# A change to a kernel

A Trainium2 kernel in raw Bass. Each change is traced through the code before it is run; then its result is given, and at the end why.

## The inputs

From the reference program:

~~~python
D_MODEL = 1024
BATCH = 1
SEQ = 512
DEPTH = 2
CTX_LEN = 256
GRID_W = 64
HEAD_DIM = 64
ROPE_PAIRS = HEAD_DIM // 4
ROPE_BASE = 10000.0
EPS = 1e-6
N_MOD = 6
NA_HEADS = 4
NA_WIN_ROWS = 8
NA_WIN_COLS = 16
NA_QBLK_W = 16
NA_KBAND_W = 32
DIFF_HEADS = 4
DIFF_QK_DIM = HEAD_DIM
DIFF_V_DIM = 2 * HEAD_DIM
DENSE_QBLOCK = 128
SWA_HEADS = 4
SWA_KV_HEADS = 2
SWA_GROUP = SWA_HEADS // SWA_KV_HEADS
SWA_WINDOW = 128
SWA_BLOCK = 128
N_BRANCH = 3
Q_NA = NA_HEADS * HEAD_DIM
Q_DIFF = DIFF_HEADS * 2 * DIFF_QK_DIM
Q_SWA = SWA_HEADS * HEAD_DIM
K_NA = NA_HEADS * HEAD_DIM
K_DIFF = DIFF_HEADS * 2 * DIFF_QK_DIM
K_SWA = SWA_KV_HEADS * HEAD_DIM
V_NA = NA_HEADS * HEAD_DIM
V_DIFF = DIFF_HEADS * DIFF_V_DIM
V_SWA = SWA_KV_HEADS * HEAD_DIM
O_NA = V_NA
O_DIFF = V_DIFF
O_SWA = SWA_HEADS * HEAD_DIM
Q_W = Q_NA + Q_DIFF + Q_SWA
K_W = K_NA + K_DIFF + K_SWA
KV_W = K_W + V_NA + V_DIFF + V_SWA
GATE_W = N_BRANCH * D_MODEL
IN_W = Q_W + KV_W + GATE_W
N_EXPERTS = 16
EC_CAPACITY = 2
def setup_inputs(seed: int = 0) -> dict:
    key = jax.random.key(seed)
    ks = jax.random.split(key, 22)
    D = D_MODEL
    def nrm(k, shape, s):
        return jax.random.normal(k, shape, jnp.float32) * s
    return {
        "x": nrm(ks[0], (BATCH, SEQ, D), 1.0),
        "c": nrm(ks[1], (BATCH, D), 1.0),
        "ctx": nrm(ks[2], (BATCH, CTX_LEN, D), 1.0),
        "c_ctx": nrm(ks[3], (D,), 1.0),
        "w_mod": nrm(ks[4], (DEPTH, D, N_MOD * D), 0.5 * D ** -0.5),
        "b_mod": nrm(ks[5], (DEPTH, N_MOD * D), 0.01),
        "norm1_g": 1.0 + nrm(ks[6], (DEPTH, D), 0.01),
        "w_in": nrm(ks[7], (DEPTH, D, IN_W), D ** -0.5),
        "na_rpb": nrm(ks[8], (DEPTH, NA_HEADS, 2 * NA_WIN_ROWS - 1, 2 * NA_WIN_COLS - 1), 0.1),
        "diff_lambda": nrm(ks[9], (DEPTH, 4, DIFF_QK_DIM), 0.1),
        "diff_subln_g": 1.0 + nrm(ks[10], (DEPTH, DIFF_V_DIM), 0.01),
        "swa_sink": nrm(ks[11], (DEPTH, SWA_HEADS), 0.5),
        "w_branch_na": nrm(ks[12], (DEPTH, O_NA, D), O_NA ** -0.5),
        "w_branch_diff": nrm(ks[13], (DEPTH, O_DIFF, D), O_DIFF ** -0.5),
        "w_branch_swa": nrm(ks[14], (DEPTH, O_SWA, D), O_SWA ** -0.5),
        "w_out": nrm(ks[15], (DEPTH, D, D), D ** -0.5),
        "norm2_g": 1.0 + nrm(ks[16], (DEPTH, D), 0.01),
        "w_router": nrm(ks[17], (DEPTH, D, N_EXPERTS), D ** -0.5),
        "w_expert_gate": nrm(ks[18], (DEPTH, N_EXPERTS, D, EXPERT_FF), D ** -0.5),
        "w_expert_up": nrm(ks[19], (DEPTH, N_EXPERTS, D, EXPERT_FF), D ** -0.5),
        "w_expert_down": nrm(ks[20], (DEPTH, N_EXPERTS, EXPERT_FF, D), EXPERT_FF ** -0.5),
        "final_g": 1.0 + nrm(ks[21], (D,), 0.01),
    }
def setup_inputs(seed=0):
    import zlib
    import numpy as np
    out = dict(_drawn_inputs(seed))
    spreads = {}
    factors = {'b_mod': 4.301,
     'norm1_g': 8.0,
     'na_rpb': 8.0,
     'diff_lambda': 6.9,
     'diff_subln_g': 8.0,
     'swa_sink': 8.0,
     'norm2_g': 7.622,
     'final_g': 5.479}
    for name, (base, spread) in spreads.items():
        noise = np.random.default_rng([zlib.crc32(name.encode()), seed]).standard_normal(out[name].shape)
        drawn = base * np.exp(spread * noise) if base else spread * noise
        out[name] = __import__('jax').numpy.asarray(drawn.astype(out[name].dtype))
    for name, factor in factors.items():
        out[name] = (out[name] * factor).astype(out[name].dtype)
    return out
~~~

## The kernel

This version passes the check below. Parts that the changes do not touch are left out, as marked.

~~~python
import math
from contextlib import ExitStack
import numpy as np
import concourse.bass as bass
from concourse import mybir
D = 1024
KD = D // 128
NC_, NL = 256, 512
NT = NC_ + NL
DEPTH = 2
# ... lines 11 to 16 stand in the diff
SCALE = 64 ** -0.5
EPS = 1e-6
FF_HALF = 512
MOD_SLOTS, QK_SLOTS, V_SLOTS, MERGE_SLOTS, OUT_SLOTS, MOE_SLOTS = 24, 8, 4, 16, 4, 12 * NE
QK0 = MOD_SLOTS
V0 = QK0 + QK_SLOTS
MERGE0 = V0 + V_SLOTS
OUT0 = MERGE0 + MERGE_SLOTS
MOE0 = OUT0 + OUT_SLOTS
LAYER_SLOTS = MOE0 + MOE_SLOTS
TOTAL_SLOTS = DEPTH * LAYER_SLOTS
O_BMOD, O_G1, O_G2, O_SUBG, O_LAM, O_SINK, O_WR = 0, 48, 56, 64, 192, 448, 452
# ... lines 29 to 34 stand in the diff
def unit_list():
    units = []
    for h in range(4):
        units.append(("na", h // 2, 8 + h // 2, 64 * h, 64 * h, h, None))
    for h in range(4):
        units.append(("diff", 2 + h, 10 + h, 256 + 128 * h, 256 + 128 * h, None, None))
    for j in range(2):
        for kv in range(2):
            head = 2 * kv + j
# ... lines 44 to 50 stand in the diff
    UNITS = unit_list()
    MAPS = [(u, half) for u in range(N_UNITS) for half in ((0, 1) if UNITS[u][0] == "diff" else (None,))]
    FIRST_MAP = [min(n for n, (v, _) in enumerate(MAPS) if v == u) for u in range(N_UNITS)]
# ... lines 54 to 72 stand in the diff
        mod = sb("mod", [128, 48, 2])
        amp = sb("amp", [128, 2, KD, 2])
# ... lines 75 to 82 stand in the diff
        sink8, ssq, rms4, rr4, zero_col = tiny[:, 68:72], tiny[:, 72:76], tiny[:, 76:80], tiny[:, 80:84], tiny[:, 84:85]
        def carve(at, *dims):
            n = int(np.prod(dims))
            assert at + n <= ARENA, (at, n)
            flat = arena[:, at:at + n]
            if len(dims) == 2:
                flat = flat.rearrange("p (a b) -> p a b", a=dims[0])
            return flat, at + n
# ... lines 91 to 95 left out
        o_tok, _ = carve(a_o, D)
        rope, a1 = carve(a_p, 2, NL)
        rot, a1 = carve(a1, NL)
        col_mask, _ = carve(a1, GRID_W)
        sq, a1 = carve(0, 2, NT)
        rstd, a1 = carve(a1, NT)
        xr, a1 = carve(a1, 2, NT)
        c_pad, a1 = carve(a1, KD, 32)
# ... lines 104 to 112 stand in the diff
        work_e, a1 = carve(a1, NT)
        pos_e, a1 = carve(a1, NT)
        mask_e, a1 = carve(a1, NT)
        zero_e, a1 = carve(a1, NT)
        best, a1 = carve(a1, 8)
        ex_t, a1 = carve(a1, 6, NE)
        red_t, a1 = carve(a1, 2, 6)
        aff_t, a1 = carve(a1, 6, NE)
        pos_t, a_s = carve(a1, 6, NE + 4)
        sel, a1 = carve(a_s, 4, 128)
        selw, a1 = carve(a1, 4, 128)
        selc, a1 = carve(a1, 2, 128)
        selcw, a1 = carve(a1, 2, 128)
        selw_t, a1 = carve(a1, NL)
        selcw_t, a1 = carve(a1, NC_)
        xs, a1 = carve(a1, KD, 128)
        xsc, a1 = carve(a1, KD, 128)
        silu, a1 = carve(0, 2, NT)
        hid, a1 = carve(a1, 2, NT)
        hid_t, a1 = carve(a1, 2, NT)
        y_pair, a1 = carve(a1, D)
        y_ctx, a1 = carve(a1, D)
        PS = [ctx.enter_context(nc.psum_tensor(f"PS{i}", [128, 1024], f32)) for i in range(4)]
        rpb_scr = [nc.dram_tensor(f"rpb_scr{L}", (60, 64, 128), f32, kind="Internal").ap() for L in range(DEPTH)]
        x_scr = nc.dram_tensor("x_scr", (128, KD, NT), f32, kind="Internal").ap()
        slot_loaded, slot_done = [sem(f"slot_loaded{s}") for s in range(RING)], sem("slot_done")
        consts_in, x_in_s, x_saved, out_done = sem("consts_in"), sem("x_in_s"), sem("x_saved"), sem("out_done")
        pad_zeroed = sem("pad_zeroed")
        small_in_s, rpb_in_s, rpb_out, bias_in, rope_in_s, x_back = (
            sems("small_in"), sems("rpb_in"), sems("rpb_out"), sems("bias_in"), sems("rope_in"), sems("x_back"))
        c_zeroed, c_ready, mod_ev, mod_tr, mod_done = (
            sems("c_zeroed"), sems("c_ready"), sems("mod_ev"), sems("mod_tr"), sems("mod_done"))
        NORMS = 2 * DEPTH + 1
        sq_done, sum_done, rms_done, xr_done, h_done = (
            sem("sq_done"), sem("sum_done"), sem("rms_done"), sem("xr_done"), sem("h_done"))
        consts_set = sem("consts_set")
        lam_in, lam_exp = sems("lam_in"), sems("lam_exp")
        qk_ev, rope_done, v_mm, v_ev, bias_done = (
            sems("qk_ev"), sems("rope_done"), sems("v_mm"), sems("v_ev"), sems("bias_done"))
        BLOCKS_BEFORE, n = {}, 0
        for L in range(DEPTH):
            for name, tokens in (("c", 0 if L == DEPTH - 1 else NC_), ("l", NL)):
                BLOCKS_BEFORE[L, name] = n
                n += tokens // 128
        q_staged, s_mm, max_done, exp_done, mix_done, pt_mm, pt_ev = (
            sem("q_staged"), sem("s_mm"), sem("max_done"), sem("exp_done"),
            sem("mix_done"), sem("pt_mm"), sem("pt_ev"))
# ... lines 160 to 167 stand in the diff
        ht_mm, ht_ev = sems("ht_mm"), sems("ht_ev")
        sel_done, selc_done, gat_mm, gat_ev, gatc_mm, gatc_ev, st_mm, st_ev = (
            sem("sel_done"), sem("selc_done"), sem("gat_mm"), sem("gat_ev"), sem("gatc_mm"),
            sem("gatc_ev"), sem("st_mm"), sem("st_ev"))
        selw_done, y_zeroed = sem("selw_done"), sems("y_zeroed")
        g_ev, hid_done, hidt_mm, hidt_ev, d_ev, dc_ev, cb_mm, cb_ev, cbc_mm, cbc_ev = (
            sem("g_ev"), sem("hid_done"), sem("hidt_mm"), sem("hidt_ev"), sem("d_ev"), sem("dc_ev"),
# ... lines 175 to 180 stand in the diff
            def done(self, ins):
                self.count += 1
                ins.then_inc(self.s, 1)
                self.engine.wait_ge(self.s, self.count + self.extra)
# ... lines 185 to 189 left out
        def finished(L, slots):
            return RING + L * LAYER_SLOTS + slots
        def pieces(last):
            return [(NC_, NT, 0)] if last else [(0, 512, 0), (512, NT, 512)]
        def segments(last):
            return [(0, NC_, NT, 0)] if last else [(1, 0, NC_, 0), (0, NC_, NT, NC_)]
# ... lines 196 to 199 left out
        block = ctx.enter_context(nc.Block())
        @block.sync
        def _(sp):
            rows = stream.rearrange("s p n -> p s n")
            def load(t, s, rotation):
                sp.wait_ge(slot_done, rotation * RING + s + 1)
                sp.dma_start(ring[:, s:s + 1, :], rows[:, bass.ds(t, 1), :]).then_inc(slot_loaded[s], 16)
            with sp.Fori(0, TOTAL_SLOTS // RING) as i:
                for s in range(RING):
# ... lines 209 to 212 left out
            sp.dma_start(out, h_fm[:, :, NC_:NT]).then_inc(out_done, 16)
            sp.wait_ge(out_done, 16)
        @block.gpsimd
        def _(pool):
            pool.dma_start(x_fm, x_in).then_inc(x_in_s, 16)
            pool.dma_start(glob[:, :], global_in).then_inc(consts_in, 16)
            for L in range(DEPTH):
                last = L == DEPTH - 1
                if L:
                    x_final(pool, L - 1)
                    pool.dma_start(x_scr, x_fm).then_inc(x_saved, 16)
# ... lines 224 to 233 left out
                for h in range(4):
                    for half in range(2):
                        first = (15 * h + 1 - half) * 64 * 128 + GRID_W - 1
                        shifted = bass.AP(rpb_scr[L].tensor, first, [[127, 64], [64 * 128, 14], [1, 64]])
                        dst = bias[64 * half:64 * half + 64, h, :].rearrange("p (r c) -> p r c", c=64)
                        pool.dma_start(dst, shifted).then_inc(bias_in[L], 16)
                def stage_queries(key, first, trips):
                    with pool.Fori(0, trips) as turn:
                        b = turn + BLOCKS_BEFORE[key]
                        for n, (u, _) in enumerate(MAPS):
# ... lines 244 to 246 left out
                                             qk[half:half + 64, UNITS[u][1], bass.ds(turn * 128 + first, 128)]
                                             ).then_inc(q_staged, 1)
                pool.wait_ge(qk_ev[L], N_Q + N_K)
                pool.wait_ge(rope_done[L], len(ROPE_BLOCKS))
# ... lines 251 to 260 stand in the diff
                n = L * LAYER_SLOTS + t
                pe.wait_ge(slot_loaded[n % RING], (rotations + n // RING + 1) * 16)
                return ring[:, n % RING, :]
            def norm_sums(n, last):
                for k in range(KD):
                    pe.wait_ge(sq_done, n * KD + k + 1)
                    for lo, hi, c in pieces(last):
# ... lines 268 to 278 stand in the diff
                    b = turn + BLOCKS_BEFORE[key]
                    def scores(n):
                        pe.wait_ge(q_staged, b * N_MAPS + n + 1)
                        pe.wait_ge(exp_done, b * N_MAPS + n + 1)
                        for lo in range(0, n_keys, 512):
                            hi = min(lo + 512, n_keys)
                            m = pe.matmul(PS[n % 2][:, lo:hi], q_pad[:, n % 2, :], qk[:, UNITS[MAPS[n][0]][2], lo:hi],
                                          start=True, stop=True)
                        m.then_inc(s_mm, 1)
                    def transposes(u):
# ... lines 289 to 293 left out
                        if u == 0:
                            pe.wait_ge(ot_ev, b + 1)
# ... lines 296 to 299 left out
                    def values(u):
                        kind, qb, kb_, vc, oc, br, sk = UNITS[u]
# ... lines 302 to 315 left out
                        if n - 3 in LAST_MAP:
                            values(LAST_MAP.index(n - 3))
                    pe.wait_ge(o_norm, b + 1)
                    for k in range(KD):
# ... lines 320 to 339 stand in the diff
                    for s in range(4):
                        w = take(L, t + s, 8 * turn) if p == 0 else ring[:, (L * LAYER_SLOTS + t + s) % RING, :]
                        for kk in range(2):
                            k = 2 * s + kk
                            row = w[:, 1024 * kk:1024 * kk + 1024]
                            n_t, width, src, at = ((2, 512, lhs, 0), (4, 256, lhs_c, 512))[p]
                            for g in range(n_t):
                                m = pe.matmul(PS[tile][128 // n_t * g:128 // n_t * (g + 1), at:at + width],
                                              src(k), row[:, width * g:width * (g + 1)],
                                              start=(k == 0), stop=(k == KD - 1))
# ... lines 350 to 355 stand in the diff
            pe.sem_inc(ot_mm, 1)
            pe.sem_inc(st_mm, 1)
            pe.wait_ge(consts_in, 16)
            pe.wait_ge(consts_set, 1)
            for L in range(DEPTH):
# ... lines 361 to 364 left out
                for r in range(3):
                    if r:
                        pe.wait_ge(mod_ev[L], r)
                    for k in range(KD):
                        w = take(L, KD * r + k)
# ... lines 370 to 372 left out
                        m.then_inc(slot_done, 1)
# ... lines 374 to 381 left out
                for s in range(QK_SLOTS):
                    if s >= 2:
                        pe.wait_ge(qk_ev[L], 2 * s - 2)
                    w = take(L, QK0 + s)
                    for j in (2 * s, 2 * s + 1):
                        if j < N_Q + N_K:
                            m = product(j % 4, w[:, 1024 * (j % 2):1024 * (j % 2) + 1024], h_fm, last and j < N_Q)
                    m.then_inc(slot_done, 1)
                wv = [take(L, V0 + s) for s in range(V_SLOTS)]
                pe.wait_ge(qk_ev[L], N_Q + N_K)
                for nb in range(NT // 128):
                    if nb >= 4:
                        pe.wait_ge(v_ev[L], nb - 3)
                    for k in range(KD):
                        for c in range(2):
                            m = pe.matmul(PS[nb % 4][:, 512 * c:512 * c + 448], h_fm[:, k, 128 * nb:128 * nb + 128],
# ... lines 398 to 401 left out
                    else:
                        m.then_inc(slot_done, V_SLOTS)
                pe.wait_ge(v_ev[L], NT // 128)
                pe.wait_ge(rope_done[L], len(ROPE_BLOCKS))
                if ctx_too:
                    heads((L, "c"), NC_ // 128, NC_)
# ... lines 408 to 424 stand in the diff
                pe.wait_ge(h_done, (2 * L + 2) * KD)
                for k in range(KD):
                    for lo, hi, c in pieces(last):
                        m = pe.matmul(PS[0][0:NE, c:c + hi - lo], small[:, O_WR + NE * k:O_WR + NE * k + NE],
                                      h2_fm[:, k, lo:hi], start=(k == 0), stop=(k == KD - 1))
# ... lines 430 to 452 left out
                def gather(p):
                    pe.wait_ge(sel_done, L * ROUNDS + p + 1)
                    for k in range(KD):
                        for nb in range(4):
                            m = pe.matmul(PS[2][:, 128 * k:128 * k + 128], h_tok[:, 2 + nb, 128 * k:128 * k + 128],
                                          sel[:, nb, :], start=(nb == 0), stop=(nb == 3))
                    m.then_inc(gat_mm, 1)
                def gather_context(p):
                    pe.wait_ge(selc_done, p + 1)
                    for k in range(KD):
                        for nb in range(2):
                            m = pe.matmul(PS[0][:, 128 * k:128 * k + 128], h_tok[:, nb, 128 * k:128 * k + 128],
# ... lines 465 to 474 left out
                def combine_context(p):
                    for c in range(4):
                        pe.wait_ge(cbc_ev, p * 4 + c + 1)
                        for k in (2 * c, 2 * c + 1):
                            at = 512 * (c % 2) + 256 * (k % 2)
                            m = pe.matmul(PS[3][:, at:at + 256], y_ctx[:, 128 * k:128 * k + 128], selcw_t,
                                          start=True, stop=True)
                        m.then_inc(cbc_mm, 1)
                    pe.wait_ge(cbc_ev, p * 4 + 4 + 2)
                gather(0)
                if ctx_too:
                    gather_context(0)
                    pe.wait_ge(gatc_ev, 1)
                pe.wait_ge(gat_ev, L * ROUNDS + 1)
                pe.wait_ge(y_zeroed[L], 1)
                with pe.Fori(0, NE // 4) as turn:
                    i = turn + L * (NE // 4)
                    for pair in range(2):
                        pr = i * 2 + pair
                        p = turn * 2 + pair
                        t = MOE0 + 24 * pair
# ... lines 496 to 563 left out
        def _(act):
            chain = Chain(act, act_chain)
            def norm(n, last, x_ready, gains, shifts, dst):
                x_ready()
                lo = NC_ if last else 0
                for k in range(KD):
                    if k >= 2:
                        act.wait_ge(sum_done, n * KD + k - 1)
                    act.activation(sq[:, k % 2, lo:NT], x_fm[:, k, lo:NT], ACT.Square).then_inc(sq_done, 1)
# ... lines 573 to 579 left out
                for k in range(KD):
                    act.wait_ge(xr_done, n * KD + k + 1)
                    for m_i, (v, a, b, c) in enumerate(segments(last)):
                        ins = act.activation(dst[:, k, a:b], xr[:, k % 2, a:b], ACT.Identity,
                                             bias=shifts(k, v), scale=gains(k, v))
                    ins.then_inc(h_done, 1)
            def modulation(L):
                for r in range(3):
                    act.wait_ge(slot_done, finished(L, KD * (r + 1)))
                    if r:
                        act.wait_ge(mod_tr[L], r)
                    act.activation(mod_row, PS[0][:, 0:512], ACT.Copy).then_inc(mod_ev[L], 1)
            def heads(key, first, trips, n_keys):
                L = key[0]
                latent = key[1] == "l"
                with act.Fori(0, trips) as turn:
                    b = turn + BLOCKS_BEFORE[key]
                    chain.enter(turn, 4)
                    def exps(n):
                        kind, qb, kb, vc, oc, br, sk = UNITS[MAPS[n][0]]
# ... lines 600 to 602 left out
                        if kind == "diff" or not latent:
                            before = MAPS[(n - 4) % N_MAPS][0] + 1 + (N_UNITS if n >= 4 else 0)
                            act.wait_ge(pt_mm, b * N_UNITS + before)
                            if sk is not None:
# ... lines 607 to 609 left out
                        else:
                            if sk is not None:
                                act.activation(tiny[:, t8 + 6:t8 + 7], sink8[:, sk:sk + 1], ACT.Exp, bias=nm, scale=SCALE)
                            act.activation(probs[:, n % 4, NC_:NT], probs[:, n % 4, NC_:NT], ACT.Exp, bias=nm,
                                           scale=SCALE, accum_out=tiny[:, t8 + 4:t8 + 5])
                            act.activation(probs[:, n % 4, 0:NC_], PS[n % 2][:, 0:NC_], ACT.Exp, bias=nm,
                                           scale=SCALE, accum_out=tiny[:, t8 + 5:t8 + 6]).then_inc(exp_done, 1)
                    def evacuate(u):
                        act.wait_ge(pt_mm, b * N_UNITS + u + 1 + N_UNITS)
                        act.wait_ge(o_mm, b * N_UNITS + u + 1)
                        act.activation(probs_t[:, u % 2, 0:n_keys], PS[2][:, 0:n_keys], ACT.Copy).then_inc(pt_ev, 1)
# ... lines 621 to 626 left out
                    for h in range(4):
                        chain.done(act.activation(junk[:, :], o_tok[:, 256 + 128 * h:384 + 128 * h], ACT.Square,
                                                  accum_out=ssq[:, h:h + 1]))
                    act.activation(rms4, ssq, ACT.Sqrt, bias=eps_col, scale=1.0 / 128).then_inc(sub_rms, 1)
                    act.wait_ge(ot_mm, b + 2)
# ... lines 632 to 645 stand in the diff
            act.sem_inc(d_ev, 1)
            act.wait_ge(consts_in, 16)
            act.wait_ge(consts_set, 1)
            for L in range(DEPTH):
# ... lines 650 to 660 left out
                norm(2 * L, False, x_ready_1, lambda k, v: amp[:, 0, k, v:v + 1], lambda k, v: mod[:, k, v:v + 1], h_fm)
# ... lines 662 to 664 left out
                for j in range(N_Q + N_K):
                    act.wait_ge(slot_done, finished(L, QK0 + j // 2 + 1))
                    lo = NC_ if last and j < N_Q else 0
                    act.activation(qk[:, j, lo:NT], PS[j % 4][:, 0:NT - lo], ACT.Copy).then_inc(qk_ev[L], 1)
                if L:
                    act.wait_ge(x_saved, 16)
# ... lines 671 to 681 stand in the diff
                     lambda k, v: mod[:, 24 + k, v:v + 1], h2_fm)
                lo = NC_ if last else 0
                act.wait_ge(lg_mm[L], 1)
                act.activation(logit_e[0:NE, lo:NT], PS[0][0:NE, 0:NT - lo], ACT.Copy).then_inc(lg_ev[L], 1)
                act.wait_ge(ex_in[L], 1)
                act.activation(ex_t[:, nb0:6, :], ex_t[:, nb0:6, :], ACT.Exp).then_inc(ex_out[L], 1)
                for n, nb in enumerate(range(nb0, 6)):
                    act.wait_ge(ht_mm[L], n + 1)
                    act.activation(h_tok[:, nb, :], PS[n % 2][:, :], ACT.Copy).then_inc(ht_ev[L], 1)
                wide = NT if ctx_too else NL
                def gathered(p):
                    act.wait_ge(gat_mm, L * ROUNDS + p + 1)
                    act.activation(xs.rearrange("p k s -> p (k s)"), PS[2][:, :], ACT.Copy).then_inc(gat_ev, 1)
                def gathered_context(p):
                    act.wait_ge(gatc_mm, p + 1)
                    act.activation(xsc.rearrange("p k s -> p (k s)"), PS[0][:, :], ACT.Copy).then_inc(gatc_ev, 1)
# ... lines 698 to 700 left out
                with act.Fori(0, NE // 4) as turn:
                    i = turn + L * (NE // 4)
                    for pair in range(2):
                        pr = i * 2 + pair
                        base = finished(L, MOE0 + 24 * pair)
                        for par in range(2):
                            act.wait_ge(slot_done, turn * 48 + base + 8 * par + 4)
# ... lines 708 to 711 left out
                        for par in range(2):
                            act.wait_ge(hidt_mm, pr * 2 + par + 1)
                            act.activation(hid_t[:, par, 0:wide], PS[3][:, 0:wide], ACT.Copy).then_inc(hidt_ev, 1)
                            act.wait_ge(slot_done, turn * 48 + base + 16 + 4 * par + 4)
                            for half in range(2):
                                ins = act.activation(y_pair[64 * par:64 * par + 64, 512 * half:512 * half + 512],
                                                     PS[0 if par else 2][64 * half:64 * half + 64, 0:512], ACT.Copy)
                            ins.then_inc(d_ev, 1)
# ... lines 720 to 723 left out
        def _(dve):
            chain = Chain(dve, dve_chain)
            done = chain.done
            def norm(n, last, x_ready):
                lo = NC_ if last else 0
# ... lines 729 to 738 left out
            def modulation(L):
                dve.wait_ge(small_in_s[L], 16)
                for r in range(3):
                    dve.wait_ge(mod_tr[L], r + 1)
                    cols = PS[1][:, 0:512].rearrange("p (c g v) -> p g c v", c=4, g=4)[:, :, :, 0:2]
                    dst = mod[:, 16 * r:16 * r + 16, :].rearrange("p (g c) v -> p g c v", g=4)
# ... lines 745 to 748 left out
                for n, off in ((0, O_G1), (1, O_G2)):
                    g = small[:, off:off + KD].unsqueeze(2).broadcast_to((128, KD, 2))
                    ins = dve.scalar_tensor_tensor(out=amp[:, n, :, :], in0=mod[:, 8 + 24 * n:16 + 24 * n, :],
# ... lines 752 to 754 left out
                ins.then_inc(mod_done[L], 1)
            def lambdas(L):
# ... lines 757 to 764 left out
                dve.tensor_scalar(g, g, 1.0 - init, None, ALU.mult).then_inc(lam_in[L], 1)
                dve.wait_ge(lam_exp[L], 1)
                dve.tensor_scalar(neg_lam, lam_b, lam_a, -init, ALU.subtract, ALU.add).then_inc(bias_done[L], 1)
            def heads(key, trips, n_keys):
# ... lines 769 to 773 left out
                with dve.Fori(0, trips) as turn:
                    b = turn + BLOCKS_BEFORE[key]
                    chain.enter(turn, steps + 1)
                    def maxima(n):
                        kind, qb, kb, vc, oc, br, sk = UNITS[MAPS[n][0]]
# ... lines 779 to 791 left out
                        if sk is not None:
                            done(dve.tensor_scalar(mx0, mx0, both, sink8[:, sk:sk + 1], ALU.max, ALU.max))
                            dve.tensor_scalar(nm, mx0, -SCALE, None, ALU.mult).then_inc(max_done, 1)
                        else:
                            dve.tensor_scalar(nm, mx0, both, -SCALE, ALU.max, ALU.mult).then_inc(max_done, 1)
# ... lines 797 to 808 left out
                    def outputs(u):
                        kind, qb, kb, vc, oc, br, sk = UNITS[u]
# ... lines 811 to 816 left out
                        if kind == "diff":
                            done(dve.reciprocal(rs, s0))
                        else:
                            if latent and sk is not None:
                                done(dve.tensor_scalar(s0, s0, s1, s2, ALU.add, ALU.add))
                            elif latent:
                                done(dve.tensor_scalar(s0, s0, s1, None, ALU.add))
                            elif sk is not None:
                                done(dve.tensor_scalar(s0, s0, s2, None, ALU.add))
                            done(dve.reciprocal(rs, s0))
                        dve.tensor_scalar(o_tok[:, oc:oc + w], PS[3][:, 512 * (u % 2):512 * (u % 2) + w], rs, None, ALU.mult
# ... lines 828 to 836 left out
                    done(dve.reciprocal(rr4, rms4))
                    dve.wait_ge(o_ev, b * N_UNITS + N_UNITS + 2)
                    for h in range(4):
                        o = o_tok[:, 256 + 128 * h:384 + 128 * h]
                        ins = dve.scalar_tensor_tensor(out=o, in0=o, scalar=rr4[:, h:h + 1],
                                                       in1=small[:, O_SUBG:O_SUBG + 128], op0=ALU.mult, op1=ALU.mult)
                    ins.then_inc(o_norm, 1)
                    if chain.count - chain.start != chain.step:
                        raise AssertionError((key, chain.count - chain.start, chain.step))
# ... lines 846 to 863 stand in the diff
            dve.sem_inc(dc_ev, 1)
            dve.memset(ones[:, :], 1.0)
            dve.memset(q_pad[:, :, :], 0.0)
            dve.memset(zero_col, 0.0)
            dve.memset(eps_col, EPS).then_inc(consts_set, 1)
            dve.wait_ge(consts_in, 16)
            for L in range(DEPTH):
# ... lines 871 to 873 left out
                lo = NC_ if last else 0
# ... lines 875 to 883 left out
                for n, j in enumerate(ROPE_BLOCKS):
# ... lines 885 to 887 left out
                    v = qk[:, j, NC_:NT]
                    done(dve.stream_shuffle(rot, v, [(c + 16) % 32 for c in range(32)]))
                    dve.tensor_tensor(v, v, rope[:, 0, :], ALU.mult)
                    done(dve.tensor_tensor(rot, rot, rope[:, 1, :], ALU.mult))
                    dve.tensor_tensor(v, v, rot, ALU.add).then_inc(rope_done[L], 1)
                for nb in range(NT // 128):
                    if nb < NT // 128 - 1:
                        dve.wait_ge(v_mm[L], nb + 1)
                    else:
                        dve.wait_ge(slot_done, finished(L, V0 + V_SLOTS))
# ... lines 898 to 901 left out
                done(dve.scalar_tensor_tensor(out=table, in0=table, scalar=1.0 / SCALE,
                                              in1=col_mask.unsqueeze(1).broadcast_to((128, 56, GRID_W)),
                                              op0=ALU.mult, op1=ALU.add))
                if ctx_too:
                    heads((L, "c"), NC_ // 128, NC_)
# ... lines 907 to 922 stand in the diff
                                                       op0=ALU.mult, op1=ALU.add)
                    ins.then_inc(out_ev[L], 1)
                dve.wait_ge(out_ev[L], KD)
                norm(2 * L + 1, last, lambda: None)
# ... lines 927 to 929 left out
                done(dve.tensor_reduce(red_t[:, 0, nb0:6], logits, AX, ALU.max))
                dve.tensor_tensor(ex_t[:, nb0:6, :], logits, red_t[:, 0, nb0:6].unsqueeze(2).broadcast_to((128, nb_n, NE)),
                                  ALU.subtract).then_inc(ex_in[L], 1)
                dve.wait_ge(ex_out[L], 1)
                done(dve.tensor_reduce(red_t[:, 1, nb0:6], ex_t[:, nb0:6, :], AX, ALU.add))
                done(dve.reciprocal(red_t[:, 0, nb0:6], red_t[:, 1, nb0:6]))
                dve.tensor_tensor(aff_t[:, nb0:6, :], ex_t[:, nb0:6, :],
                                  red_t[:, 0, nb0:6].unsqueeze(2).broadcast_to((128, nb_n, NE)), ALU.mult
                                  ).then_inc(aff_done[L], 1)
                done(dve.memset(zero_e[0:NE, :], 0.0))
                dve.wait_ge(at_mm[L], 1)
                dve.tensor_copy(aff_e[0:NE, lo:NT], PS[2][0:NE, lo:NT])
                done(dve.tensor_copy(work_e[0:NE, lo:NT], PS[2][0:NE, lo:NT]))
                for v, a, b, c in segments(last):
                    work = work_e[0:NE, a:b]
                    for _ in range((CAP_C if v else CAP_L) // 8):
                        done(dve.max(best[0:NE, :], work))
                        done(dve.match_replace(work, best[0:NE, :], work, -1.0))
                done(dve.tensor_tensor(mask_e[0:NE, lo:NT], work_e[0:NE, lo:NT], aff_e[0:NE, lo:NT], ALU.not_equal))
# ... lines 949 to 959 left out
                def pick(dst, pos, tokens, first, n_experts, cap):
                    shape = (128, tokens[1] - tokens[0], n_experts, cap)
                    at = pos[:, tokens[0]:tokens[1], bass.ds(first, n_experts)].unsqueeze(3).broadcast_to(shape)
                    slot = iota[:, 0:cap].unsqueeze(1).unsqueeze(1).broadcast_to(shape)
                    return dve.tensor_tensor(dst.rearrange("p n (e s) -> p n e s", s=cap), at, slot, ALU.is_equal)
                def weigh(dst, tokens, first, n_experts, cap):
                    shape = (128, tokens[1] - tokens[0], n_experts, cap)
# ... lines 967 to 977 left out
                def combined_context(p):
                    for c in range(4):
                        dve.wait_ge(cbc_mm, p * 4 + c + 1)
                        for k in (2 * c, 2 * c + 1):
                            at = 512 * (c % 2) + 256 * (k % 2)
                            ins = dve.scalar_tensor_tensor(out=x_fm[:, k, 0:NC_], in0=PS[3][:, at:at + 256],
                                                           scalar=mod[:, 40 + k, 1:2], in1=x_fm[:, k, 0:NC_],
                                                           op0=ALU.mult, op1=ALU.add)
                        ins.then_inc(cbc_ev, 1)
# ... lines 987 to 993 left out
                with dve.Fori(0, NE // 4) as turn:
                    i = turn + L * (NE // 4)
                    chain.enter(turn, 3 if ctx_too else 2)
                    for pair in range(2):
# ... lines 998 to 1011 left out
                        for par in range(2):
                            dve.wait_ge(g_ev, pr * 2 + par + 1)
                            dve.wait_ge(slot_done, turn * 48 + base + 8 * par + 8)
# ... lines 1015 to 1024 left out
                        if ctx_too:
                            for par in range(2):
                                q = 2 * pair + par
                                dve.wait_ge(slot_done, turn * 48 + base + 16 + 4 * par + 4)
                                for g in range(4):
                                    ins = dve.tensor_copy(y_ctx[32 * q:32 * q + 32, 256 * g:256 * g + 256],
                                                          PS[0 if par else 2][32 * g:32 * g + 32, 512:768])
                                ins.then_inc(dc_ev, 1)
# ... lines 1033 to 1055 left out
def layer_stream(l, a):
# ... lines 1057 to 1074 left out
    gate, up, down = (a[n][l].reshape(NE, 4, 2, 128, D).transpose(0, 1, 3, 2, 4).reshape(NE, 4, 128, SLOT)
# ... lines 1076 to 1082 left out
def kernel(**inputs):
# ... lines 1084 to 1090 left out
    x_fm = tokens.T.reshape(KD, 128, NT).transpose(1, 0, 2)
# ... lines 1092 to 1111 left out
~~~

## The check

Each version is built for the chip and then run in the instruction-level simulator with its race detector on. The run must end, and the outputs must be finite and agree with the reference within bounds. A version can fail by a data race, a semaphore race, a deadlock, NaN or inf, wrong values, a read of memory that it has not written, or a refusal by the build. The simulator fills memory that was never written with NaN and refuses most reads of bytes that still belong to an earlier tile. The race detector takes semaphore waits and drains, with what follows from them, as order. Queue order serves between TensorE's matmuls and transposes, except in the row-tile case below; on another engine it does not order a compute instruction's write after an earlier compute instruction's read, whatever the distance. It also counts as data races, when nothing orders them, two engines on one PSUM bank and 32-partition quadrant, reads included; two matmuls from different row tiles of one tiling mode into one bank and quadrant; and two Pool instructions in which different Q7 cores both read or both write the same 16 partitions, the cores being counted from each operand's start partition. A wait on an engine's compute instruction covers its earlier compute instructions. Most reads of SBUF or PSUM bytes last written under another tensor's name are refused, padding included.

## Change 1, to the kernel above

~~~diff
--- before.py
+++ after.py
@@ -11,6 +11,7 @@
 GRID_W = 64
 NE = 16
 CAP_L, CAP_C = 2 * NL // NE, 2 * NC_ // NE
+W_BUFS = 3
 SLOT = 2048
 RING = 6
 NEG = -1.0e30
@@ -29,6 +30,8 @@
 SMALL = O_WR + 128
 O_C, O_FG, O_ID, O_IOTA = 0, 16, 24, 152
 GLOBAL = O_IOTA + 64
+ARENA = 27030
+REGIONS = (("region_x", KD * NT), ("region_h", KD * NT), ("arena", ARENA))
 N_Q, N_K = 8, 7
 ROPE_BLOCKS = (2, 3, 4, 5, 6, 7, 10, 11, 12, 13, 14)
 N_UNITS, N_MAPS = 12, 16
@@ -44,7 +47,7 @@
             units.append(("swa", 6 + j, 14, 768 + 64 * kv, 768 + 64 * head, 4, head))
     return units
 def build(nc, stream, x_in, small_in, global_in, rope_in, mask_in, rpb_in, out):
-    f32 = mybir.dt.float32
+    f32, f32r = mybir.dt.float32, mybir.dt.float32r
     ALU = mybir.AluOpType
     ACT = mybir.ActivationFunctionType
     AX = mybir.AxisListType.X
@@ -54,19 +57,13 @@
     LAST_MAP = [max(n for n, (v, _) in enumerate(MAPS) if v == u) for u in range(N_UNITS)]
     ctx = ExitStack()
     with ctx:
-        def sb(name, shape):
-            return ctx.enter_context(nc.sbuf_tensor(name, shape, f32))
+        def sb(name, shape, dtype=f32, stack=ctx):
+            return stack.enter_context(nc.sbuf_tensor(name, shape, dtype))
         def sem(name):
             return ctx.enter_context(nc.semaphore(name))
         def sems(name):
             return [sem(f"{name}{L}") for L in range(DEPTH)]
         ring = sb("ring", [128, RING, SLOT])
-        region_x = sb("region_x", [128, KD * NT])
-        region_h = sb("region_h", [128, KD * NT])
-        x_fm = region_x[:, :].rearrange("p (k t) -> p k t", k=KD)
-        o_fm = x_fm
-        h_fm = region_h[:, :].rearrange("p (k t) -> p k t", k=KD)
-        h_tok = region_h[:, :].rearrange("p (n d) -> p n d", n=NT // 128)
         small = sb("small", [128, SMALL])
         glob = sb("glob", [128, GLOBAL])
         ones = sb("ones", [128, 128])
@@ -75,8 +72,18 @@
         tiny = sb("tiny", [128, 96])
         junk = sb("junk", [128, 128])
         q_pad = sb("q_pad", [128, 2, 128])
-        ARENA = 27030
-        arena = sb("arena", [128, ARENA])
+        with ExitStack() as place:
+            region_x, region_h, arena = (sb(n, [128, w], f32, place) for n, w in REGIONS)
+        region_x_r, region_h_r = (sb(n + "_r", [128, w], f32r) for n, w in REGIONS[:2])
+        merge_out = sb("merge_out", [128, KD + 3, NT])
+        h_hi_r = sb("h_hi_r", [128, KD, NT], f32r)
+        o_hi_r = sb("o_hi_r", [128, KD, NT], f32r)
+        w_hi_r = sb("w_hi_r", [128, W_BUFS, 1024], f32r)
+        w_lo_r = sb("w_lo_r", [128, W_BUFS, 1024], f32r)
+        x_fm = region_x[:, :].rearrange("p (k t) -> p k t", k=KD)
+        o_fm = x_fm
+        h_fm = region_h[:, :].rearrange("p (k t) -> p k t", k=KD)
+        h_tok = region_h[:, :].rearrange("p (n d) -> p n d", n=NT // 128)
         ident = glob[:, O_ID:O_ID + 128]
         iota = glob[:, O_IOTA:O_IOTA + 64]
         eps_col, neg_lam, lam_a, lam_b = (tiny[:, c:c + 1] for c in (64, 65, 66, 67))
@@ -104,9 +111,12 @@
         mod_row, a1 = carve(a1, 512)
         rpb_pad = arena[0:60, a1:a1 + 128]
         lam_t, _ = carve(a1 + 128, 64)
-        y_fm, a1 = carve(0, KD, NT)
-        gate, a1 = carve(a1, 3, NT)
-        term, _ = carve(a1, 3, NT)
+        y_fm = merge_out[:, 0:KD, :]
+        gate = merge_out[:, KD:KD + 3, :]
+        h_hi, a1 = carve((KD + 3) * NT, KD, NT)
+        o_hi, a1 = carve(a1, KD, NT)
+        w_hi, a1 = carve(a1, W_BUFS, 1024)
+        h_lo_r, o_lo_r = (r[:, :].rearrange("p (k t) -> p k t", k=KD) for r in (region_h_r, region_x_r))
         h2_fm, a_e = carve(KD * NT, KD, NT)
         logit_e, a1 = carve(a_e, NT)
         aff_e, a1 = carve(a1, NT)
@@ -160,8 +170,9 @@
         o_mm, o_ev, sub_rms, o_norm, ot_mm, ot_ev = (
             sem("o_mm"), sem("o_ev"), sem("sub_rms"), sem("o_norm"),
             sem("ot_mm"), sem("ot_ev"))
-        gate_mm, gate_ev, br_mm, br_ev, y_done, out_ev = (
-            sems("gate_mm"), sems("gate_ev"), sems("br_mm"), sems("br_ev"), sems("y_done"), sems("out_ev"))
+        gate_ev, br_ev, y_done, out_ev = sems("gate_ev"), sems("br_ev"), sems("y_done"), sems("out_ev")
+        prod_mm, w_hi_done, w_lo_done, hi_done, lo_done = (
+            sem("prod_mm"), sem("w_hi_done"), sem("w_lo_done"), sem("hi_done"), sem("lo_done"))
         lg_mm, lg_ev, lt_mm, ex_in, ex_out, aff_done, at_mm, pos_done, pos_tr, router_done = (
             sems("lg_mm"), sems("lg_ev"), sems("lt_mm"), sems("ex_in"), sems("ex_out"), sems("aff_done"),
             sems("at_mm"), sems("pos_done"), sems("pos_tr"), sems("router_done"))
@@ -175,6 +186,10 @@
             sem("cb_mm"), sem("cb_ev"), sem("cbc_mm"), sem("cbc_ev"))
         dve_chain, act_chain = sem("dve_chain"), sem("act_chain")
         ROUNDS, ROUNDS_C = NE // 2 + 1, NE // 4 + 1
+        def products(L, n):
+            return 6 + 7 * KD * L + n
+        def units(L, n):
+            return products(L, 6 * (n // 4) + n % 4 if n <= 4 * KD else 2 * KD + n)
         class Chain:
             def __init__(self, engine, s):
                 self.engine, self.s, self.count, self.extra = engine, s, 0, 0
@@ -251,10 +266,26 @@
                 if not last:
                     stage_queries((L, "c"), 0, NC_ // 128)
                 stage_queries((L, "l"), NC_, NL // 128)
+                def lower_weights(n, i=0):
+                    pool.wait_ge(w_hi_done, 5 * KD * L + n + 1 + i * 12)
+                    slot = (L * LAYER_SLOTS + MERGE0 + n // 2) % RING
+                    ins = pool.tensor_tensor(w_lo_r[:, n % W_BUFS, :], ring[:, slot, 1024 * (n % 2):1024 * (n % 2) + 1024],
+                                             w_hi[:, n % W_BUFS, :], ALU.subtract)
+                    ins.then_inc(w_lo_done, 1)
+                    if n % 2:
+                        pool.wait_ge(w_lo_done, 5 * KD * L + n + 1 + i * 12)
+                        pool.sem_inc(slot_done, 1)
+                with pool.Fori(0, 2) as i:
+                    for n in range(12):
+                        lower_weights(n, i)
+                for n in range(24, 34):
+                    lower_weights(n)
                 pool.wait_ge(y_done[L], KD + 1)
                 if L:
                     pool.wait_ge(x_saved, 16)
                 pool.dma_start(x_fm, x_scr if L else x_in).then_inc(x_back[L], 16)
+                for n in range(34, 5 * KD):
+                    lower_weights(n)
         @block.tensor
         def _(pe):
             def take(L, t, rotations=0):
@@ -268,11 +299,11 @@
                         m = pe.matmul(PS[2][:, c:c + hi - lo], ones[:, :], sq[:, k % 2, lo:hi],
                                       start=(k == 0), stop=(k == KD - 1))
                     m.then_inc(sum_done, 1)
-            def product(tile, weights, moving, last, kn=KD, start=True):
-                for k in range(kn):
+            def product(tile, weights, moving, last):
+                for k in range(KD):
                     for lo, hi, c in pieces(last):
                         m = pe.matmul(PS[tile][:, c:c + hi - lo], weights[:, 128 * k:128 * k + 128],
-                                      moving[:, k, lo:hi], start=(k == 0), stop=(k == kn - 1))
+                                      moving[:, k, lo:hi], start=(k == 0), stop=(k == KD - 1))
                 return m
             def heads(key, trips, n_keys):
                 with pe.Fori(0, trips) as turn:
@@ -320,20 +351,30 @@
                         m = pe.transpose(PS[2][:, 128 * k:128 * k + 128], o_tok[:, 128 * k:128 * k + 128], ident)
                     m.then_inc(ot_mm, 1)
                 pe.wait_ge(ot_ev, BLOCKS_BEFORE[key] + trips + 1)
-            def merge_block(L, j, t, rotations):
+            def split_product(tile, n, hi, lo_, last, k0=0, kn=KD, arriving=None):
+                b = n % W_BUFS
+                for k in range(k0, k0 + kn):
+                    if arriving is not None:
+                        pe.wait_ge(lo_done, arriving + k + 1)
+                    for lo, hi_t, c in pieces(last):
+                        for w, v in ((w_hi_r, hi), (w_hi_r, lo_), (w_lo_r, hi)):
+                            m = pe.matmul(PS[tile][:, c:c + hi_t - lo], w[:, b, 128 * k:128 * k + 128], v[:, k, lo:hi_t],
+                                          start=(k == k0 and w is w_hi_r and v is hi),
+                                          stop=(k == k0 + kn - 1 and w is w_lo_r))
+                m.then_inc(prod_mm, 1)
+            def merge_block(L, j, i=0):
                 last = L == DEPTH - 1
-                wa = take(L, t, rotations)
-                pe.wait_ge(br_ev[L], 3 * j + 1)
-                product(0, wa[:, 0:1024], h_fm, last).then_inc(gate_mm[L], 1)
-                pe.wait_ge(br_ev[L], 3 * j + 2)
-                product(1, wa[:, 1024:2048], h_fm, last).then_inc(slot_done, 1)
-                wb = take(L, t + 1, rotations)
-                pe.wait_ge(br_ev[L], 3 * j + 3)
-                product(2, wb[:, 0:1024], h_fm, last).then_inc(gate_mm[L], 1)
+                block = 3 * i + j
+                for br in range(3):
+                    pe.wait_ge(w_lo_done, 5 * KD * L + 4 * block + br + 1)
+                    pe.wait_ge(br_ev[L], 3 * block + br + 1)
+                    split_product(br, 4 * j + br, h_hi_r, h_lo_r, last,
+                                  arriving=3 * KD * L if j == 0 and br == 0 else None)
+                pe.wait_ge(w_lo_done, 5 * KD * L + 4 * block + 4)
                 for br, (k0, kn) in enumerate(((0, 2), (2, 4), (6, 2))):
-                    pe.wait_ge(gate_ev[L], 3 * j + br + 1)
-                    m = product(br, wb[:, 1024 + 128 * k0:2048], o_fm[:, k0:KD, :], last, kn)
-                    m.then_inc(slot_done if br == 2 else br_mm[L], 1)
+                    pe.wait_ge(gate_ev[L], 3 * block + br + 1)
+                    split_product(br, 4 * j + 3, o_hi_r, o_lo_r, last, k0, kn,
+                                  arriving=(3 * L + 1) * KD if j == 0 else None)
             def expert_up(L, turn, t, tile, lhs, lhs_c, ctx_too):
                 passes = (0, 1) if ctx_too else (0,)
                 for p in passes:
@@ -350,6 +391,7 @@
                         if p == passes[-1]:
                             m.then_inc(slot_done, 1)
             pe.sem_inc(slot_done, RING)
+            pe.sem_inc(prod_mm, 6)
             pe.sem_inc(s_mm, 2)
             pe.sem_inc(pt_mm, N_UNITS)
             pe.sem_inc(o_mm, 2)
@@ -408,17 +450,17 @@
                 heads((L, "l"), NL // 128, NT)
                 with pe.Fori(0, 2) as i:
                     for j in range(3):
-                        merge_block(L, 3 * i + j, MERGE0 + 2 * j, i)
+                        merge_block(L, j, i)
                 for j in (6, 7):
-                    merge_block(L, j, MERGE0 + 2 * j, 0)
-                pe.wait_ge(y_done[L], KD + 1)
-                for s in range(OUT_SLOTS):
-                    if s >= 2:
-                        pe.wait_ge(out_ev[L], 2 * s - 2)
-                    w = take(L, OUT0 + s)
-                    for j in (2 * s, 2 * s + 1):
-                        m = product(j % 4, w[:, 1024 * (j % 2):1024 * (j % 2) + 1024], y_fm, last)
-                    m.then_inc(slot_done, 1)
+                    merge_block(L, j)
+                for j in range(KD):
+                    pe.wait_ge(w_lo_done, 5 * KD * L + 4 * KD + j + 1)
+                    if j < 3:
+                        pe.wait_ge(br_ev[L], 3 * KD + j + 1)
+                    elif j >= 4:
+                        pe.wait_ge(out_ev[L], j - 3)
+                    split_product(j % 4, 4 * KD + j, h_hi_r, h_lo_r, last,
+                                  arriving=(3 * L + 2) * KD if j == 0 else None)
                 pe.wait_ge(out_ev[L], KD)
                 norm_sums(2 * L + 1, last)
                 nb0 = 2 if last else 0
@@ -632,14 +674,24 @@
                     act.activation(o_fm[:, :, bass.ds(turn * 128 + first, 128)],
                                    PS[2][:, :].rearrange("p (k t) -> p k t", k=KD), ACT.Copy).then_inc(ot_ev, 1)
                 chain.leave(trips)
-            def merge_block(L, j, done):
+            def upper_weights(L, n, i=0):
+                slot = L * LAYER_SLOTS + MERGE0 + n // 2
+                if n % 2 == 0:
+                    act.wait_ge(slot_loaded[slot % RING], (i + slot // RING + 1) * 16)
+                act.wait_ge(prod_mm, units(L, n + 1 - W_BUFS) + i * 18)
+                act.activation(w_hi_r[:, n % W_BUFS, :], ring[:, slot % RING, 1024 * (n % 2):1024 * (n % 2) + 1024],
+                               ACT.Copy).then_inc(w_hi_done, 1)
+            def upper(dst, src, k, lo):
+                act.activation(dst[:, k, lo:NT], src[:, k, lo:NT], ACT.Copy).then_inc(hi_done, 1)
+            def merge_block(L, j, i=0):
                 lo = NC_ if L == DEPTH - 1 else 0
-                for br in range(3):
-                    if br == 1:
-                        act.wait_ge(slot_done, done)
-                    else:
-                        act.wait_ge(gate_mm[L], 2 * j + 1 + br // 2)
-                    act.activation(gate[:, br, lo:NT], PS[br][:, 0:NT - lo], ACT.Sigmoid).then_inc(gate_ev[L], 1)
+                for u in range(4):
+                    upper_weights(L, 4 * j + u + 2, i)
+                    if u == 0:
+                        act.wait_ge(y_done[L], 3 * i + j + 1)
+                    if u < 3:
+                        act.wait_ge(prod_mm, products(L, 6 * j + u + 1) + i * 18)
+                        act.activation(gate[:, u, lo:NT], PS[u][:, 0:NT - lo], ACT.Sigmoid).then_inc(gate_ev[L], 1)
             act.sem_inc(exp_done, 2)
             act.sem_inc(pt_ev, 1)
             act.sem_inc(ot_ev, 1)
@@ -671,11 +723,25 @@
                 if ctx_too:
                     heads((L, "c"), 0, NC_ // 128, NC_)
                 heads((L, "l"), NC_, NL // 128, NT)
+                lo = NC_ if last else 0
+                upper_weights(L, 0)
+                act.wait_ge(ot_ev, BLOCKS_BEFORE[L, "l"] + NL // 128 + 1)
+                for k in range(KD):
+                    upper(h_hi_r, h_fm, k, lo)
+                upper_weights(L, 1)
+                for k in range(KD):
+                    upper(o_hi_r, o_fm, k, lo)
                 with act.Fori(0, 2) as i:
                     for j in range(3):
-                        merge_block(L, 3 * i + j, finished(L, MERGE0 + 2 * j + 1) + i * 6)
+                        merge_block(L, j, i)
                 for j in (6, 7):
-                    merge_block(L, j, finished(L, MERGE0 + 2 * j + 1))
+                    merge_block(L, j)
+                act.wait_ge(prod_mm, products(L, 6 * KD - 3))
+                for k in range(KD):
+                    act.wait_ge(y_done[L], k + 2)
+                    upper(h_hi_r, y_fm, k, lo)
+                for n in range(4 * KD + 2, 5 * KD):
+                    upper_weights(L, n)
                 def x_ready_2():
                     act.wait_ge(out_ev[L], KD)
                 norm(2 * L + 1, last, x_ready_2, lambda k, v: amp[:, 1, k, v:v + 1],
@@ -846,18 +912,18 @@
                 chain.leave(trips)
             def merge_block(L, j, finish):
                 lo = NC_ if L == DEPTH - 1 else 0
-                dve.wait_ge(y_done[L], j + 1)
                 for br in range(3):
-                    if br == 2:
-                        dve.wait_ge(slot_done, finish)
-                    else:
-                        dve.wait_ge(br_mm[L], 2 * j + 1 + br)
-                    dve.tensor_tensor(term[:, br, lo:NT], gate[:, br, lo:NT], PS[br][:, 0:NT - lo], ALU.mult
+                    dve.wait_ge(prod_mm, finish + br)
+                    dve.tensor_tensor(gate[:, br, lo:NT], gate[:, br, lo:NT], PS[br][:, 0:NT - lo], ALU.mult
                                       ).then_inc(br_ev[L], 1)
                 dve.wait_ge(br_ev[L], 3 * j + 6)
-                done(dve.tensor_tensor(term[:, 0, lo:NT], term[:, 0, lo:NT], term[:, 1, lo:NT], ALU.add))
+                done(dve.tensor_tensor(gate[:, 0, lo:NT], gate[:, 0, lo:NT], gate[:, 1, lo:NT], ALU.add))
                 dst = y_fm[:, bass.ds(j, 1), lo:NT]
-                dve.tensor_tensor(dst, term[:, 0:1, lo:NT], term[:, 2:3, lo:NT], ALU.add).then_inc(y_done[L], 1)
+                dve.tensor_tensor(dst, gate[:, 0:1, lo:NT], gate[:, 2:3, lo:NT], ALU.add).then_inc(y_done[L], 1)
+            def lower(n, dst, src, rounded, k, lo):
+                dve.wait_ge(hi_done, n * KD + k + 1)
+                dve.tensor_tensor(dst[:, k, lo:NT], src[:, k, lo:NT], rounded[:, k, lo:NT], ALU.subtract
+                                  ).then_inc(lo_done, 1)
             dve.sem_inc(o_ev, 2)
             dve.sem_inc(cb_ev, 4)
             dve.sem_inc(cbc_ev, 2)
@@ -907,16 +973,22 @@
                 heads((L, "l"), NL // 128, NT)
                 dve.sem_inc(br_ev[L], 3)
                 dve.sem_inc(y_done[L], 1)
+                for k in range(KD):
+                    lower(3 * L, h_lo_r, h_fm, h_hi, k, lo)
+                for k in range(KD):
+                    lower(3 * L + 1, o_lo_r, o_fm, o_hi, k, lo)
                 with dve.Fori(0, 2) as i:
                     chain.enter(i, 3)
                     for j in range(3):
-                        merge_block(L, 3 * i + j, finished(L, MERGE0 + 2 * j + 2) + i * 6)
+                        merge_block(L, 3 * i + j, products(L, 6 * j + 4) + i * 18)
                 chain.leave(2)
                 for j in (6, 7):
-                    merge_block(L, j, finished(L, MERGE0 + 2 * j + 2))
+                    merge_block(L, j, products(L, 6 * j + 4))
+                for k in range(KD):
+                    lower(3 * L + 2, h_lo_r, y_fm, h_hi, k, lo)
                 dve.wait_ge(x_back[L], 16)
                 for j in range(KD):
-                    dve.wait_ge(slot_done, finished(L, OUT0 + j // 2 + 1))
+                    dve.wait_ge(prod_mm, products(L, 6 * KD + j + 1))
                     for v, a, b, c in segments(last):
                         ins = dve.scalar_tensor_tensor(out=x_fm[:, j, a:b], in0=PS[j % 4][:, c:c + b - a],
                                                        scalar=mod[:, 16 + j, v:v + 1], in1=x_fm[:, j, a:b],
~~~

### Trace

1. Hunks in order.
 - Constants: `W_BUFS = 3`, `ARENA` and `REGIONS` at module level.
 - Allocation: `region_x`, `region_h`, `arena` enter a short stack `place`. Then `region_x_r`, `region_h_r`, `merge_out`, `h_hi_r`, `o_hi_r`, `w_hi_r`, `w_lo_r` are allocated.
 - Views: `y_fm`, `gate` move to `merge_out`; `h_hi`, `o_hi`, `w_hi` are carved from `arena`; `h_lo_r`, `o_lo_r` view the `_r` regions.
 - Semaphores: `gate_mm`, `br_mm` go; `prod_mm`, `w_hi_done`, `w_lo_done`, `hi_done`, `lo_done` come.
 - Pool: `lower_weights` writes `w_lo_r` and increments `slot_done`.
 - PE: `split_product` in PS[0..3]; the merge and out loops no longer increment `slot_done`.
 - ACT: `upper_weights`, `upper`, new merge waits.
 - DVE: `lower`, in-place `gate`, waits on `prod_mm`.

2. Addresses. `place` closes before the new tensors, so they take the freed bytes in order. `region_x_r` and `region_h_r` cover their namesakes (6144 words each). Over the arena: `merge_out` 11*768 = 8448 words, `h_hi_r` 8448–14592, `o_hi_r` 14592–20736, `w_hi_r` 20736–23808, `w_lo_r` 23808–26880. The total is 26880 ≤ 27030. The carve `h_hi` at `(KD + 3) * NT` = 8448, then `o_hi` 14592 and `w_hi` 20736, meets the same bytes. Space does not grow and offsets agree.

3. Does ACT overwrite live attention data? `upper_weights(L, 0)` follows ACT's own `heads`, which waits `ot_mm` b+2, so PE's transposes of `o_tok` are complete, and PE had waited `o_norm`. The score, value and normalization work precedes that. `upper(h_hi_r, ...)` additionally waits `ot_ev`. The arena's attention contents are dead by then.

4. Are the weight counts right? `prod_mm` starts at 6. A block adds 3 gates and 3 branches, 6; eight blocks give 48, eight out products give 56 = 7*KD, matching `products`. `units(L, -2)` is 6*(-1)+2 = -4, threshold 2 at L=0, met at once. In the loop, n=2 waits `units(0)` = 6; n=13 (j=2, u=3) waits `units(11)` = 6*2+3 = 15 more. On trip i=1 the offset is 18 = three blocks, and 12 weights are six slots, one ring turn. For the last, n=39 waits `units(37)` = 16+37 = 53: 48 plus five out products. Before buffer n%3 is rewritten, unit n-3 is complete. The same order reaches Pool through `w_hi_done`, covering `w_lo_r`.

5. Can the two-ahead scheme block? For block 0, weights 0 and 1 precede the loop; u=0 gives 2 and u=1 gives 3, the branch unit, after `units(1)`. PE's branches need three gates, and ACT issues gate 2 before `upper_weights` 5, which waits only three products. The next u=0 waits all six, whose weights and gates exist. After block 7 ACT waits `products(6*KD-3)` = 45, block 7's gates, then `y_done` 2 to 9, which DVE raises without it. No cycle appears.

6. PSUM order. Block b's gate product in PS[br] waits `br_ev` 3b+br+1, the previous DVE read with the seed of 3. The branch product waits `gate_ev`. Out products 0–2 wait 25, 26, 27; product 3 uses PS[3], idle since the heads; 4–7 wait `out_ev` 1–4. Each accumulation starts only at the first hi/hi matmul and is read after `prod_mm`. The 512 and 256 column pieces sit in different banks. Nothing collides.

7. In-place low parts. `lower` waits `hi_done`, so ACT has read chunk k before DVE overwrites it. PE waits `lo_done` per chunk. In the third split, ACT waits 45 products before replacing `h_hi_r`, when every gate product is done. `x_back` overwrites `region_x` only after `y_done` KD+1, which follows the last branches. Data order holds.

8. Who wrote the bytes, under which name? ACT writes `h_hi_r`: `upper(h_hi_r, h_fm, k, lo)` → `act.activation(dst[:, k, lo:NT], ...)`. DVE then executes `lower(3 * L, h_lo_r, h_fm, h_hi, k, lo)`, whose second input is `rounded[:, k, lo:NT]` = `h_hi`, a carve of tensor `arena`. At L=0, k=0 these are words 8448–9215, last written under `h_hi_r`. The wait on `hi_done` orders the accesses but does not change the name. The check refuses most reads of bytes last written under another tensor's name.

9. Is that isolated? `o_hi` against `o_hi_r` is the same pattern, and Pool reads `w_hi[:, n % W_BUFS, :]` after ACT wrote `w_hi_r`. By contrast `y_fm` and `gate` are written and read as `merge_out`, and `h_lo_r` is written and read as `region_h_r`; those close. No write under `arena` stands between `upper` and `lower`.

10. Does moving `slot_done` to Pool keep its increments ordered? Pool's last step waits `w_lo_done` for n=39 and then does `pool.sem_inc(slot_done, 1)`. PE can leave its own `w_lo_done` wait at the same count, go through the norm and router, and increment `slot_done` in `expert_up` after slots MOE0..MOE0+3. Their loads need slots only through MOE0-3, so they do not require Pool's last increment (slot MOE0-1). The printed lines order those two increments by nothing, and SP's wait before loading MOE0+5 could be met by either. The omitted DVE and ACT lines could hold an order, but none is shown. This lies later, in the experts.

11. Operand rules: Pool's subtraction reads and writes SBUF only, legal under the Trainium skill's PSUM page, which bars GpSimd from PSUM alone. DVE's gate product takes one PSUM input, also allowed there.

12. Weighing: the cross-name read in step 8 occurs on every schedule in layer 0's first split, or equally at Pool's first `w_hi` read. The semaphore ordering doubt of step 10 comes afterwards. The forecast is a refused read of bytes belonging to another tensor's name, with a semaphore race as the alternative should aliased reads be accepted.

Verdict before the run: it reads memory that it has not written, or goes out of bounds (chance of passing: 13 in 100).

### Result

The version read memory that it had not written, or went out of bounds.

~~~text
RuntimeError: Attempt to read data for sbuf tensor arena (id: 17) accessed memory that's potentially conflicting with
  - h_hi_r (line 61, 
~~~

## Trying a fix

Steps 8 and 9 found it: id 17 is `arena`, whose carve `h_hi` is read; line 61, where the message is cut, belongs to `h_hi_r`, the writer. All three carves must become the written tensors. Step 10's unordered `slot_done` increments need a PE wait too.

~~~diff
--- before.py
+++ after.py
@@ -114,7 +114,5 @@
         y_fm = merge_out[:, 0:KD, :]
         gate = merge_out[:, KD:KD + 3, :]
-        h_hi, a1 = carve((KD + 3) * NT, KD, NT)
-        o_hi, a1 = carve(a1, KD, NT)
-        w_hi, a1 = carve(a1, W_BUFS, 1024)
+        h_hi, o_hi, w_hi = h_hi_r, o_hi_r, w_hi_r
         h_lo_r, o_lo_r = (r[:, :].rearrange("p (k t) -> p k t", k=KD) for r in (region_h_r, region_x_r))
         h2_fm, a_e = carve(KD * NT, KD, NT)
@@ -463,4 +461,5 @@
                                   arriving=(3 * L + 2) * KD if j == 0 else None)
                 pe.wait_ge(out_ev[L], KD)
+                pe.wait_ge(slot_done, finished(L, MOE0))
                 norm_sums(2 * L + 1, last)
                 nb0 = 2 if last else 0
~~~

All three subtractions now read the name that ACT wrote; addresses and space stay. `finished(L, MOE0)` counts through Pool's increment for n=39, which needs only `prod_mm` 53 in layer 0, so PE's new wait cannot block it, and expert increments follow it. Remaining risks are the build's acceptance of a float32r input beside a float32 one on DVE and Pool, and an arena read in left-out lines that relied on older bytes. A pass is likelier than not. Chance of passing: 77 in 100.

The patched version passed the check.

The pass confirms that the three tensors may be read as float32r on DVE and Pool. The first hunk only quiets the check: the three subtractions read the same bytes in the same order, now under the writer's name and dtype. It gives up `carve`'s check against `ARENA` for these three. The PE wait was not tested alone, and calling it needed was a guess at left-out lines. "`prod_mm` 53" is false: `products` adds 6, so n=39 waits for 59. By the diff's numbering line 61 is the `return` in `sb`, through which every SBUF tensor is allocated; the name in the message, not the line, identifies `h_hi_r`. The patched version was not run on a chip.

## Why change 1 failed

The deciding rule is stated in the check: most reads of bytes last written under another tensor's name are refused. Before the change `y_fm`, `gate` and `term` were carves of `arena`, written and read under that one name.

Only the checker objects to this fault: the carve offsets equal the allocation offsets and `hi_done` orders the read, so a chip would fetch the intended bytes (not run).

The trace in hindsight. The forecast was right. Step 8 decided it, by following the name of `rounded` after the write through `h_hi_r`; step 9 extended it to `o_hi` and `w_hi`.

Step 2 assumed that the closed stack's bytes are reused; the message's overlap of `arena` with `h_hi_r` supports it.

Steps 4 and 5 give 53 and 45 as the values of `units(37)` and `products(6*KD-3)`. Those numbers count products alone; with the seed of 6 the waits in layer 0 are for 59 and 51, and the conclusions drawn from them stand.

Step 10's doubt remains unsettled, since it lies later and rested partly on left-out lines. The patched version removes it: PE waits for `slot_done` to reach `finished(L, MOE0)`, which counts Pool's last increment of the layer, before PE's expert increments.

To carry over. When a change makes two tensors share bytes, check that every reader uses the tensor name that last wrote those bytes; equal offsets and a semaphore wait do not satisfy this checker.
